# A change to a kernel

A Trainium2 kernel in Tile. Each change is traced through the code before it is run; then its result is given, and at the end why.

## The inputs

From the reference program:

~~~python
D_MODEL = 1024
BATCH = 1
SEQ = 1024
DEPTH = 1
SSD_D_INNER = 1024
SSD_HEAD_DIM = 64
SSD_HEADS = SSD_D_INNER // SSD_HEAD_DIM
SSD_GROUPS = 2
SSD_D_STATE = 128
SSD_CONV = 4
SSD_CHUNK = 128
SSD_CONV_DIM = SSD_D_INNER + 2 * SSD_GROUPS * SSD_D_STATE
SSD_NORM_EPS = 1e-5
DA_HEADS = 8
DA_HEAD_DIM = 64
DA_WIDTH = DA_HEADS * 2 * DA_HEAD_DIM
ROPE_THETA = 500000.0
ROPE_DIM = DA_HEAD_DIM // 4
Q_BLOCK = 128
SUBLN_EPS = 1e-5
D_FF = 2816
FFN_CONV = 3
N_BRANCH = 2
NORM_EPS = 1e-6
IN_SPLITS = (
    SSD_D_INNER,
    SSD_D_INNER + SSD_CONV_DIM,
    SSD_D_INNER + SSD_CONV_DIM + SSD_HEADS,
    SSD_D_INNER + SSD_CONV_DIM + SSD_HEADS + DA_WIDTH,
    SSD_D_INNER + SSD_CONV_DIM + SSD_HEADS + 2 * DA_WIDTH,
    SSD_D_INNER + SSD_CONV_DIM + SSD_HEADS + 3 * DA_WIDTH,
)
IN_WIDTH = SSD_D_INNER + SSD_CONV_DIM + SSD_HEADS + 3 * DA_WIDTH + N_BRANCH * D_MODEL
kernel_name = 'hybrid_ssd_diffattn_gated_convffn'
~~~

The reference program's inputs, by name, type and shape:

~~~text
x: float32 [1, 1024, 1024]
c: float32 [1, 1024]
w_ada: float32 [1, 1024, 6144]
b_ada: float32 [1, 6144]
pre_norm1_w: float32 [1, 1024]
w_in: float32 [1, 1024, 7696]
conv_ssd_w: float32 [1, 4, 1536]
conv_ssd_b: float32 [1, 1536]
dt_bias: float32 [1, 16]
a_log: float32 [1, 16]
d_skip: float32 [1, 16]
ssd_norm_w: float32 [1, 1024]
w_ssd_o: float32 [1, 1024, 1024]
lambda_q1: float32 [1, 64]
lambda_k1: float32 [1, 64]
lambda_q2: float32 [1, 64]
lambda_k2: float32 [1, 64]
subln_w: float32 [1, 128]
w_attn_o: float32 [1, 1024, 1024]
w_out: float32 [1, 1024, 1024]
post_norm1_w: float32 [1, 1024]
pre_norm2_w: float32 [1, 1024]
w_up: float32 [1, 1024, 5632]
conv_ffn_w: float32 [1, 3, 5632]
conv_ffn_b: float32 [1, 5632]
w_down: float32 [1, 2816, 1024]
post_norm2_w: float32 [1, 1024]
~~~

## The kernel

This version passes the check below. Parts that the changes do not touch are left out, as marked.

~~~python
import math
from contextlib import ExitStack
import numpy as np
import concourse.bass as bass
import concourse.tile as tile
from concourse import mybir
from concourse._compat import with_exitstack
F32 = mybir.dt.float32
F32R = mybir.dt.float32r
AF = mybir.ActivationFunctionType
ALU = mybir.AluOpType
AX = mybir.AxisListType
P = 128
D = 1024
S = 1024
HALF = 512
KD = D // P
NH = 16
NFF = 22
# ... lines 20 to 22 left out
V_B1S, V_B1C, V_PN1, V_CW, V_CB, V_SN, V_SUB, V_FW, V_FB = 0, 8, 16, 24, 72, 84, 92, 93, 225
NVEC = 269
R_DTB, R_AL, R_DS, R_LAM = 0, 16, 32, 48
NROW = 48 + 256
class Slots:
# ... lines 28 to 31 left out
    def get(self, name, dtype=F32, shape=(P, D)):
        k = self.free_list.pop(0)
        t = self.pool.tile(list(shape), dtype, tag=f"s{k}", name=name, bufs=1)
        self.of[id(t)] = (k, t)
        return t
    def put(self, *tiles):
        for t in tiles:
            k, _ = self.of.pop(id(t))
            self.free_list.append(k)
@with_exitstack
def kernel_body(ctx: ExitStack, tc: tile.TileContext, a: dict, out: bass.AP, dbg=None):
    nc = tc.nc
    V, A, G, T, SP = nc.vector, nc.scalar, nc.gpsimd, nc.tensor, nc.sync
    cp = ctx.enter_context(tc.tile_pool(name="cp", bufs=1))
    wp = ctx.enter_context(tc.tile_pool(name="wp", bufs=1))
    sp = ctx.enter_context(tc.tile_pool(name="sp", bufs=1))
    pp = ctx.enter_context(tc.tile_pool(name="pp", bufs=1, space=bass.MemoryType.PSUM))
    dp = ctx.enter_context(tc.tile_pool(name="dp", bufs=1, space=bass.MemoryType.DRAM))
    SL = Slots(sp, NSLOT)
    def const(name, shape, dtype=F32):
        return cp.tile(shape, dtype, tag=name, name=name)
    def ps_mm(name):
        return pp.tile([P, 2, HALF], F32, tag="mm", name=name, bufs=2)
    def ps_wa(name):
        return pp.tile([P, HALF], F32, tag="wa", name=name, bufs=2)
    def ps_wb(name):
        return pp.tile([P, HALF], F32, tag="wb", name=name, bufs=1)
    def ps_wc(name):
        return pp.tile([P, HALF], F32, tag="wc", name=name, bufs=1)
    def split(hi, lo, raw):
        A.activation(hi, raw, AF.Copy)
        V.tensor_tensor(lo, raw, hi.bitcast(F32), op=ALU.subtract)
    def load_block(ap, name):
        raw = wp.tile([P, KD, P], F32, tag="wraw", name=f"{name}_raw", bufs=3)
        SP.dma_start(raw.rearrange("p k c -> p (k c)"), ap)
        hi = wp.tile([P, KD, P], F32R, tag="whi", name=f"{name}_hi", bufs=4)
        lo = wp.tile([P, KD, P], F32R, tag="wlo", name=f"{name}_lo", bufs=4)
        split(hi, lo, raw)
        return hi, lo
    def load_moving(src, k0, nk, c0, w, name):
        raw = wp.tile([P, nk, w], F32, tag="wraw", name=f"{name}_raw", bufs=3)
        SP.dma_start(raw, src[k0 * P : (k0 + nk) * P, c0 : c0 + w].rearrange("(k p) c -> p k c", p=P))
        hi = wp.tile([P, nk, w], F32R, tag="whi", name=f"{name}_hi", bufs=4)
        lo = wp.tile([P, nk, w], F32R, tag="wlo", name=f"{name}_lo", bufs=4)
        split(hi, lo, raw)
        return hi, lo
    def mm3(ps, pairs):
        n = len(pairs)
        for i, ((lh, ll), (rh, rl)) in enumerate(pairs):
            T.matmul(ps, lh, rh, start=(i == 0), stop=False)
            T.matmul(ps, lh, rl, start=False, stop=False)
            T.matmul(ps, ll, rh, start=False, stop=(i == n - 1))
    def block_half(ps, w, x, half):
        mm3(ps, [((w[0][:, k, :], w[1][:, k, :]), (x[k][half][:, 0, :], x[k][half][:, 1, :])) for k in range(KD)])
    def new_hl(name):
        return SL.get(name, F32R, (P, 2, HALF))
# ... lines 88 to 99 stand in the diff
    SP.dma_start(tri, a["tri"])
    maskneg = const("maskneg", [P, P])
    SP.dma_start(maskneg, a["maskneg"])
    selr = const("selr", [32, NH])
# ... lines 104 to 179 stand in the diff
        A.activation(u, pf, AF.Identity, scale=cw[:, 3:4], bias=vec[:, V_CB + b : V_CB + b + 1])
        for d in (1, 2, 3):
            V.scalar_tensor_tensor(u[:, d:], pf[:, : S - d], cw[:, 3 - d : 4 - d], u[:, d:], op0=ALU.mult, op1=ALU.add)
        o = SL.get(f"xbcT{b}")
        A.activation(o, u, AF.Silu)
        xbcT.append(o)
    SL.put(*cu)
    xsT, BT, CT = xbcT[:8], xbcT[8:10], xbcT[10:12]
# ... lines 188 to 203 stand in the diff
    dtr, dt, la, acum, ea, cd, dte, sp0_ = (sm1[:, n] for n in range(8))
    acx = sm2[:, 0:256].rearrange("p (c h) -> p c h", c=8)
    sp1_ = sm2[:, 256:384]
# ... lines 207 to 213 stand in the diff
        for i in range(8):
            ps = ps_mm(f"z{c0}_{i}")[:, 0, :wdt]
            half, q = divmod(i, 4)
            tsl = slice(q * P, (q + 1) * P)
            mm3(ps, [((hT[k][half][:, 0, tsl], hT[k][half][:, 1, tsl]), (wz[k // 2][0][:, k % 2, :], wz[k // 2][1][:, k % 2, :])) for k in range(KD)])
            lo = 0
            if c0 == 0:
                lo = NH
                V.tensor_tensor(dtr[:, i, :], ps[:, :NH], rows[:, R_DTB : R_DTB + NH], op=ALU.add)
# ... lines 223 to 229 left out
    CH = 8 * NH
# ... lines 231 to 237 left out
    V.tensor_scalar(t1, t0, 2.0, None, op0=ALU.add)
    V.reciprocal(t1, t1)
    V.tensor_tensor(t0, t0, t1, op=ALU.mult)
    V.tensor_tensor(t1, t0, t0, op=ALU.mult)
    dtf = f(dt)
    V.tensor_scalar(dtf, t1, 2.0 / 15, 2.0 / 13, op0=ALU.mult, op1=ALU.add)
    for m in (11, 9, 7, 5, 3, 1):
        V.tensor_tensor(dtf, dtf, t1, op=ALU.mult)
        V.tensor_scalar(dtf, dtf, 2.0 / m, None, op0=ALU.add)
    V.tensor_tensor(dtf, dtf, t0, op=ALU.mult)
    V.scalar_tensor_tensor(dtf, x_, 0.0, dtf, op0=ALU.max, op1=ALU.add)
    A.activation(aexp, rows[:, R_AL : R_AL + NH], AF.Exp)
    V.scalar_tensor_tensor(la, dt, -1.0, aexp[:, None, :].broadcast_to([P, 8, NH]), op0=ALU.mult, op1=ALU.mult)
    pa = ps_wa("acum_ps")
    T.matmul(pa[:, :CH], tri, f(la), start=True, stop=True)
    T.matmul(pa[:, CH : 2 * CH], ones, f(la), start=True, stop=True)
    V.tensor_copy(f(acum), pa[:, :CH])
    A.activation(f(ea), f(acum), AF.Exp)
    A.activation(f(cd), pa[:, CH : 2 * CH], AF.Exp)
    V.tensor_tensor(f(dte), pa[:, CH : 2 * CH], f(acum), op=ALU.subtract)
    A.activation(f(dte), f(dte), AF.Exp)
    hi_r = hi_t
    V.tensor_copy(hi_r, acum)
    V.tensor_copy(acx[:, :, :NH], hi_r.bitcast(F32))
    V.tensor_tensor(acx[:, :, NH:], acum, hi_r.bitcast(F32), op=ALU.subtract)
    acT = SL.get("acT", F32R, (P, S))
    for half in range(2):
        pt = ps_wa(f"acT_ps{half}")
        for q in range(4):
            T.transpose(pt[:32, q * P : (q + 1) * P], acx[:, 4 * half + q, :], ident)
        V.tensor_copy(acT[:32, half * HALF : (half + 1) * HALF], pt[:32, :])
    SL.put(hi_t)
    dump("dt", dtf)
    dump("acum", f(acum))
    GW = HALF
    RH = NH // 2
# ... lines 274 to 279 stand in the diff
    zt = SL.get("zt")
    ssy = const("ssy", [P, 8, 2])
    v3 = lambda t: t.rearrange("p (h d) -> p h d", d=64)
    bc64 = lambda t: t[:, :, None].broadcast_to([P, RH, 64])
    for c in range(8):
        tok = slice(c * P, (c + 1) * P)
        y = yt[c % 2]
        SP.dma_start(zt, zd[c])
        for g in range(2):
            hs = slice(g * RH, (g + 1) * RH)
            gs = slice(g * GW, (g + 1) * GW)
# ... lines 291 to 298 stand in the diff
            T.matmul(pc[:, :P], BT[g][:, tok], CT[g][:, tok], start=True, stop=True)
            T.transpose(pc[:, P : 2 * P], BT[g][:, tok], ident)
            V.tensor_tensor(cbm[:, g, :], pc[:, :P], tri, op=ALU.mult)
            A.copy(btok[:, g, :], pc[:, P : 2 * P])
            for b4 in range(2):
                pb = ps_wa(f"pb{c}_{g}_{b4}")
                for r in range(4):
                    h = g * RH + 4 * b4 + r
# ... lines 307 to 315 stand in the diff
                T.matmul(py[:, r * 64 : (r + 1) * 64], M[g][:, r, :], xd[:, g * GW + r * 64 : g * GW + (r + 1) * 64], start=True, stop=True)
            V.tensor_tensor(y[:, gs], py, y[:, gs], op=ALU.add)
            pn, po = prev[c % 2], prev[(c + 1) % 2]
            if c > 0:
                pq = ps_wc(f"po{c}_{g}")
                T.matmul(pq, CT[g][:, tok], po[:, g, :], start=True, stop=True)
                V.tensor_tensor(v3(tt[:, gs]), v3(pq), bc64(ea[:, c, hs]), op=ALU.mult)
                G.tensor_tensor(y[:, gs], y[:, gs], tt[:, gs], op=ALU.add)
            if c < 7:
                pst = ps_wc(f"pst{c}_{g}")
                T.matmul(pst, btok[:, g, :], xdd[:, gs], start=True, stop=True)
                if c > 0:
                    G.tensor_tensor(v3(pn[:, g, :]), v3(po[:, g, :]), bc64(cd[:, c, hs]), op=ALU.mult)
                    V.tensor_tensor(pn[:, g, :], pst, pn[:, g, :], op=ALU.add)
                else:
                    A.copy(pn[:, g, :], pst)
        V.tensor_tensor(y, y, zt, op=ALU.mult)
        for g in range(2):
            A.activation(tt[:, g * GW : (g + 1) * GW], y[:, g * GW : (g + 1) * GW], AF.Square, accum_out=ssy[:, c, g : g + 1])
        rstd_of(ssy[:, c, :], ssy[:, c, :], 1.0 / (4 * GW), 1e-5)
# ... lines 336 to 342 stand in the diff
            ps = ps_mm(f"v{vh}_{i}")[:, 0, :]
# ... lines 344 to 363 stand in the diff
        for q in range(4):
            SP.dma_start(yr[q], yd[4 * half + q])
        for k in range(KD):
            ps = ps_wa(f"ytr{k}_{half}")
            for q in range(4):
                T.transpose(ps[:, q * P : (q + 1) * P], yr[q][:, k * P : (k + 1) * P], ident)
            nw = vec[:, V_SN + k : V_SN + k + 1]
# ... lines 371 to 378 stand in the diff
        w = load_block(a["w_ssd_o"][j], f"wso{j}")
        ps = ps_mm(f"so{j}")
        SP.dma_start(gth, gsd[j])
        for half in range(2):
            block_half(ps[:, half, :], w, yT, half)
# ... lines 384 to 404 stand in the diff
    lams = const("lams", [P, 2])
    nlam = const("nlam", [P, 1])
    rl = rows[:, R_LAM : R_LAM + 256].rearrange("p (a b d) -> p a b d", a=2, b=2)
    V.tensor_tensor(lamt, rl[:, :, 0, :], rl[:, :, 1, :], op=ALU.mult)
    V.reduce_sum(lams, lamt, axis=AX.X)
    A.activation(lams, lams, AF.Exp)
    V.tensor_tensor(nlam, lams[:, 1:2], lams[:, 0:1], op=ALU.subtract)
# ... lines 412 to 425 stand in the diff
    aTs = [SL.get(f"aT{i}", F32, (P, 2, 4, P)) for i in range(1)]
    osb = SL.get("osb", F32, (P, 2, 4, P))
# ... lines 428 to 433 stand in the diff
                ps = ps_wa(f"{wn}p{j}_{half}")
                block_half(ps, w, hT, half)
                A.activation(qf[:, half * HALF : (half + 1) * HALF], ps, AF.Copy, scale=0.125 if t == 0 else 1.0)
            V.stream_shuffle(sw, qf, perm)
# ... lines 438 to 444 stand in the diff
    coef = const("coef", [P, 2])
# ... lines 446 to 452 stand in the diff
                i = 4 * grp + qi
                L = (i + 1) * P
                bq = i % 2
                tsl = slice(i * P, (i + 1) * P)
                pr = pt_[bq]
                for s in range(2):
                    rsl = slice(64 * s, 64 * s + 64)
# ... lines 460 to 466 stand in the diff
                V.reciprocal(rsm[:, qi, :], ssum[:, bq, :])
                V.scalar_tensor_tensor(coef[:, bq : bq + 1], ssum[:, bq, 0:1], nlam, rsm[:, qi, 1:2], op0=ALU.mult, op1=ALU.mult)
                V.scalar_tensor_tensor(pr[0][:, :L], pr[1][:, :L], coef[:, bq : bq + 1], pr[0][:, :L], op0=ALU.mult, op1=ALU.add)
                for k0 in range(0, i + 1, 4):
                    nk = min(4, i + 1 - k0)
                    ptr = ps_wb(f"at{j}_{i}_{k0}")
                    at = aTs[0][:, (k0 // 4 + i) % 2]
                    for k in range(nk):
                        T.transpose(ptr[:, k * P : (k + 1) * P], pr[0][:, (k0 + k) * P : (k0 + k + 1) * P], ident)
# ... lines 476 to 482 stand in the diff
            V.tensor_tensor(sqt, rsm[:, :, 0], rsm[:, :, 0], op=ALU.mult)
            V.tensor_tensor(sqt, sqt, sso, op=ALU.mult)
            rstd_of(sqt, sqt, 1.0 / P, 1e-5)
            V.tensor_tensor(sqt, sqt, rsm[:, :, 0], op=ALU.mult)
            V.tensor_tensor(ob, po, sqt[:, :, None].broadcast_to([P, 4, P]), op=ALU.mult)
            ptr = ps_wb(f"ot{j}_{grp}")
            for qi in range(4):
                T.transpose(ptr[:, qi * P : (qi + 1) * P], ob[:, qi, :], ident)
            oe = osb[:, 1].rearrange("p q d -> p (q d)")
            A.activation(oe, ptr, AF.Copy, scale=subw)
            SP.dma_start(atd[j][:, grp * HALF : (grp + 1) * HALF], oe)
    def gate_att(j):
        w = load_block(a["w_gate"][8 + j], f"wga{j}")
        for half in range(2):
            ps = ps_wa(f"ga{j}_{half}")
            block_half(ps, w, hT, half)
# ... lines 499 to 510 stand in the diff
        for j in range(8):
            SP.dma_start(dbg["att"][j], atd[j])
    if dbg is not None and "ms" in dbg:
        for j in range(8):
            SP.dma_start(dbg["ms"][j], msd[j])
    oT = [[new_hl(f"oT{k}_{h}") for h in range(2)] for k in range(KD)]
    stg = [SL.get(f"stg{i}") for i in range(2)]
    for half in range(2):
# ... lines 519 to 522 left out
    mT = [[new_hl(f"mT{k}_{h}") for h in range(2)] for k in range(KD)]
    gth = SL.get("gth2")
    mst = SL.get("mst")
    mt = SL.get("mt")
    for j in range(8):
        w = load_block(a["w_attn_o"][j], f"wao{j}")
        ps = ps_mm(f"ao{j}")
        SP.dma_start(gth, gad[j])
        SP.dma_start(mst, msd[j])
        for half in range(2):
            block_half(ps[:, half, :], w, oT, half)
            hsl = slice(half * HALF, (half + 1) * HALF)
            V.scalar_tensor_tensor(mt[:, hsl], gth[:, hsl], 1.0, ps[:, half, :], op0=ALU.add, op1=ALU.mult)
            V.tensor_tensor(mt[:, hsl], mt[:, hsl], mst[:, hsl], op=ALU.add)
            split(mT[j][half][:, 0, :], mT[j][half][:, 1, :], mt[:, hsl])
# ... lines 538 to 550 stand in the diff
    rsm2 = const("rsm2", [P, 8])
    for half in range(2):
# ... lines 553 to 594 stand in the diff
                T.transpose(ps[:, q * P : (q + 1) * P], xr[q][:, k * P : (k + 1) * P], ident)
            A.copy(h2T[k][half][:, 0, :], ps)
# ... lines 597 to 603 stand in the diff
    for fb in range(NFF):
        g_ = ug[fb % 2]
        v_ = uv[0]
        for u, b in ((g_, fb), (v_, NFF + fb)):
            w = load_block(a["w_up"][b], f"wu{b}")
            ps = ps_mm(f"up{b}")
            for half in range(2):
                block_half(ps[:, half, :], w, h2T, half)
            pf = ps.rearrange("p h t -> p (h t)")
# ... lines 613 to 615 left out
                V.scalar_tensor_tensor(u[:, d:], pf[:, : S - d], fw[:, 2 - d : 3 - d], u[:, d:], op0=ALU.mult, op1=ALU.add)
        A.activation(g_, g_, AF.Gelu_apprx_tanh)
        V.tensor_tensor(g_, g_, v_, op=ALU.mult)
        gT[fb] = new_hl(f"gT{fb}")
        split(gT[fb][:, 0, :], gT[fb][:, 1, :], g_[:, :HALF])
        SP.dma_start(gd[fb], g_[:, HALF:])
    SL.put(*ug, *uv)
    for k in range(KD):
# ... lines 624 to 632 stand in the diff
    for half in range(2):
        if half == 1:
            old = gT
            gT = [None] * NFF
            for fb in range(NFF):
                SL.put(old[fb])
            for fb in range(NFF):
                gT[fb] = new_hl(f"gU{fb}")
                st = gst[:, fb % 2, :]
                SP.dma_start(st, gd[fb])
                split(gT[fb][:, 0, :], gT[fb][:, 1, :], st)
        for ch in range(2):
            if ch == 0:
                acs = [ps_wa(f"fx{half}_0"), ps_wa(f"fx{half}_1"), ps_wb(f"fx{half}_2"), ps_wc(f"fx{half}_3")]
# ... lines 647 to 677 stand in the diff
        w.reshape(8, 128, -1, 128).transpose(2, 1, 0, 3).reshape(w.shape[1] // 128, 128, 1024)
    )
    cols = lambda v: v.reshape(-1, 128).T
    w_in = f("w_in")
    z, xbc, dtc, q, k, v, gates = np.split(w_in, [1024, 2560, 2576, 3600, 4624, 5648], axis=1)
    b_ada = f("b_ada")
    taps = lambda w: w.reshape(w.shape[0], -1, 128).transpose(2, 1, 0).reshape(128, -1)
    vec = np.concatenate(
        [cols(b_ada[:1024]), cols(b_ada[1024:2048]), cols(f("pre_norm1_w")), taps(f("conv_ssd_w")), cols(f("conv_ssd_b")),
         cols(f("ssd_norm_w")), cols(f("subln_w")), taps(f("conv_ffn_w")), cols(f("conv_ffn_b"))], axis=1)
    rows = np.concatenate([f("dt_bias"), f("a_log"), f("d_skip"), f("lambda_q1"), f("lambda_k1"), f("lambda_q2"), f("lambda_k2")])[None]
    norms = np.stack([f("post_norm1_w"), f("pre_norm2_w"), f("pre_norm2_w"), f("post_norm2_w")])
# ... lines 690 to 693 left out
    ropc = np.ones((128, 1024), np.float32)
    rops = np.zeros((128, 1024), np.float32)
# ... lines 696 to 737 left out
~~~

## The check

Each version is built for the chip and then run in the instruction-level simulator with its race detector on. The run must end, and the outputs must be finite and agree with the reference within bounds. A version can fail by a data race, a semaphore race, a deadlock, NaN or inf, wrong values, a read of memory that it has not written, or a refusal by the build. The simulator fills memory that was never written with NaN and refuses most reads of bytes that still belong to an earlier tile. Tile gives a tile its slot at its first write; tiles of one tag take their slots in the order in which the code first writes them, while other ready work may be reordered; a deadlock over slots is found when the kernel is built.

## Change 1, to the kernel above

~~~diff
--- before.py
+++ after.py
@@ -88,12 +88,96 @@
     def dump(name, ap):
         if dbg is not None and name in dbg:
             SP.dma_start(dbg[name], ap)
+    cT = const("cT", [P, KD])
+    SP.dma_start(cT, a["cT"])
     ident = const("ident", [P, P])
     SP.dma_start(ident, a["ident"])
-    cT = const("cT", [P, KD])
-    SP.dma_start(cT, a["cT"])
     vec = const("vec", [P, NVEC])
     SP.dma_start(vec, a["vec"])
+    ones = const("ones", [P, P])
+    V.memset(ones, 1.0)
+    nhalf = const("nhalf", [P, 8])
+    V.memset(nhalf, -0.5)
+    def rstd_of(dst, ss, mean_scale, eps):
+        V.tensor_scalar(dst, ss, mean_scale, eps, op0=ALU.mult, op1=ALU.add)
+        G.tensor_tensor(dst, dst, nhalf[:, : dst.shape[-1]], op=ALU.pow)
+    scl = const("scl", [P, KD])
+    A.activation(scl, cT, AF.Silu)
+    xhT = [SL.get(f"xhT{k}") for k in range(KD)]
+    hT = [[new_hl(f"hT{k}_{h}") for h in range(2)] for k in range(KD)]
+    ss1 = const("ss1", [P, 8])
+    rs1 = const("rs1", [P, 8])
+    xts = [SL.get(f"xt{i}") for i in range(8)]
+    junk = SL.get("junk0")
+    adat = [SL.get(f"adat{i}", F32, (P, 4, 2, P)) for i in range(4)]
+    acc0 = [SL.get(f"acc0_{i}", F32, (P, 2, P)) for i in range(2)]
+    vev = SL.get("vev", F32, (P, 2, HALF))
+    sh1 = const("sh1", [P, KD])
+    a1 = const("a1", [P, KD])
+    def load_x(half):
+        for q in range(4):
+            i = 4 * half + q
+            SP.dma_start(xts[i], a["x"][i * P : (i + 1) * P, :])
+    def norm_x(half):
+        for q in range(4):
+            i = 4 * half + q
+            A.activation(junk, xts[i], AF.Square, accum_out=ss1[:, i : i + 1])
+        hs = slice(4 * half, 4 * half + 4)
+        rstd_of(rs1[:, hs], ss1[:, hs], 1.0 / D, 1e-6)
+        for q in range(4):
+            i = 4 * half + q
+            V.tensor_scalar(xts[i], xts[i], rs1[:, i : i + 1], None, op0=ALU.mult)
+    def load_mod(j):
+        for b in range(2):
+            for g in range(2):
+                SP.dma_start(
+                    adat[(2 * j + b) % 4][:, :, g, :],
+                    a["w_ada"][b * HALF : (b + 1) * HALF, g * D + j * P : g * D + (j + 1) * P].rearrange("(k p) c -> p k c", p=P),
+                )
+    def mod(j):
+        acc = acc0[j % 2]
+        for k in range(KD):
+            wt = adat[(2 * j + k // 4) % 4][:, k % 4]
+            if k == 0:
+                V.tensor_scalar(acc, wt, scl[:, 0:1], None, op0=ALU.mult)
+            else:
+                V.scalar_tensor_tensor(acc, wt, scl[:, k : k + 1], acc, op0=ALU.mult, op1=ALU.add)
+        mp = ps_wb(f"mod{j}")
+        for g in range(2):
+            T.matmul(mp[:, 2 * g : 2 * g + 2], acc[:, g, :], ones[:, 0:2], start=True, stop=True)
+        V.tensor_tensor(sh1[:, j : j + 1], mp[:, 0:1], vec[:, V_B1S + j : V_B1S + j + 1], op=ALU.add)
+        V.tensor_tensor(a1[:, j : j + 1], mp[:, 2:3], vec[:, V_B1C + j : V_B1C + j + 1], op=ALU.add)
+        V.scalar_tensor_tensor(a1[:, j : j + 1], a1[:, j : j + 1], 1.0, vec[:, V_PN1 + j : V_PN1 + j + 1], op0=ALU.add, op1=ALU.mult)
+    def make_h(k, half):
+        ps = ps_wc(f"xtr{k}_{half}")
+        for q in range(4):
+            T.transpose(ps[:, q * P : (q + 1) * P], xts[4 * half + q][:, k * P : (k + 1) * P], ident)
+        xh = xhT[k][:, half * HALF : (half + 1) * HALF]
+        A.activation(hT[k][half][:, 0, :], ps, AF.Identity, scale=a1[:, k : k + 1], bias=sh1[:, k : k + 1])
+        V.tensor_scalar(xh, ps, a1[:, k : k + 1], sh1[:, k : k + 1], op0=ALU.mult, op1=ALU.add)
+        V.tensor_tensor(hT[k][half][:, 1, :], xh, hT[k][half][:, 0, :].bitcast(F32), op=ALU.subtract)
+    load_x(0)
+    load_mod(0)
+    norm_x(0)
+    load_x(1)
+    norm_x(1)
+    w0 = [load_block(a["w_xbc"][0], "wx0"), load_block(a["w_xbc"][1], "wx1"), load_block(a["w_gate"][0], "wgs0")]
+    px0 = [ps_mm("xbc0"), ps_mm("xbc1")]
+    pg0 = [ps_wa("gs0_0"), ps_wa("gs0_1")]
+    for k in range(KD):
+        if k + 1 < KD:
+            load_mod(k + 1)
+        mod(k)
+        for half in range(2):
+            make_h(k, half)
+            for b in range(3):
+                o = px0[b][:, half, :] if b < 2 else pg0[half]
+                wh, wl = w0[b][0][:, k, :], w0[b][1][:, k, :]
+                xh_, xl_ = hT[k][half][:, 0, :], hT[k][half][:, 1, :]
+                T.matmul(o, wh, xh_, start=(k == 0), stop=False)
+                T.matmul(o, wh, xl_, start=False, stop=False)
+                T.matmul(o, wl, xh_, start=False, stop=(k == KD - 1))
+    SL.put(junk, *adat, *acc0, *xts, *xhT)
     rows = const("rows", [P, NROW])
     SP.dma_start(rows, a["rows"].broadcast_to([P, NROW]))
     tri = const("tri", [P, P])
@@ -104,76 +188,32 @@
     SP.dma_start(selr, a["sel"])
     sel = const("sel_r", [32, NH], F32R)
     V.tensor_copy(sel, selr)
-    ones = const("ones", [P, P])
-    V.memset(ones, 1.0)
-    nhalf = const("nhalf", [P, 8])
-    V.memset(nhalf, -0.5)
-    def rstd_of(dst, ss, mean_scale, eps):
-        V.tensor_scalar(dst, ss, mean_scale, eps, op0=ALU.mult, op1=ALU.add)
-        G.tensor_tensor(dst, dst, nhalf[:, : dst.shape[-1]], op=ALU.pow)
-    scl = const("scl", [P, KD])
-    A.activation(scl, cT, AF.Silu)
-    def ada_col(g, acc):
-        for k in range(KD):
-            wt = wp.tile([P, D], F32, tag="wraw", name=f"ada{g}_{k}", bufs=3)
-            SP.dma_start(wt, a["w_ada"][k * P : (k + 1) * P, g * D : (g + 1) * D])
-            if k == 0:
-                V.tensor_scalar(acc, wt, scl[:, 0:1], None, op0=ALU.mult)
-            else:
-                V.scalar_tensor_tensor(acc, wt, scl[:, k : k + 1], acc, op0=ALU.mult, op1=ALU.add)
-    acc_sh = SL.get("acc_sh")
-    acc_sc = SL.get("acc_sc")
-    ada_col(0, acc_sh)
-    ada_col(1, acc_sc)
-    xhT = [SL.get(f"xhT{k}") for k in range(KD)]
-    hT = [[new_hl(f"hT{k}_{h}") for h in range(2)] for k in range(KD)]
-    ss1 = const("ss1", [P, 8])
-    rs1 = const("rs1", [P, 8])
-    xts = [SL.get(f"xt{i}") for i in range(4)]
-    junk = SL.get("junk0")
+    zd = [dp.tile([P, D], F32, tag=f"zd{i}", name=f"zd{i}") for i in range(8)]
+    vd = [dp.tile([P, D], F32, tag=f"vd{i}", name=f"vd{i}") for i in range(8)]
+    yd = [dp.tile([P, D], F32, tag=f"yd{i}", name=f"yd{i}") for i in range(8)]
+    gsd = [dp.tile([P, S], F32, tag=f"gsd{j}", name=f"gsd{j}") for j in range(8)]
+    gad = [dp.tile([P, S], F32, tag=f"gad{j}", name=f"gad{j}") for j in range(8)]
+    msd = [dp.tile([P, S], F32, tag=f"msd{j}", name=f"msd{j}") for j in range(8)]
+    atd = [dp.tile([P, S], F32, tag=f"atd{j}", name=f"atd{j}") for j in range(8)]
+    x1d = [dp.tile([P, D], F32, tag=f"x1d{i}", name=f"x1d{i}") for i in range(8)]
+    gd = [dp.tile([P, HALF], F32, tag=f"gd{i}", name=f"gd{i}") for i in range(NFF)]
+    rowd = [dp.tile([1, D], F32, tag=f"rowd{i}", name=f"rowd{i}") for i in range(4)]
+    def gate_out(ps, half, dst):
+        e = vev[:, half, :]
+        A.activation(e, ps, AF.Tanh, scale=0.5)
+        SP.dma_start(dst[:, half * HALF : (half + 1) * HALF], e)
     for half in range(2):
-        for q in range(4):
-            i = 4 * half + q
-            SP.dma_start(xts[q], a["x"][i * P : (i + 1) * P, :])
-            A.activation(junk, xts[q], AF.Square, accum_out=ss1[:, i : i + 1])
-        hs = slice(4 * half, 4 * half + 4)
-        rstd_of(rs1[:, hs], ss1[:, hs], 1.0 / D, 1e-6)
-        for q in range(4):
-            i = 4 * half + q
-            V.tensor_scalar(xts[q], xts[q], rs1[:, i : i + 1], None, op0=ALU.mult)
-        for k in range(KD):
-            ps = ps_wa(f"xtr{k}_{half}")
-            for q in range(4):
-                T.transpose(ps[:, q * P : (q + 1) * P], xts[q][:, k * P : (k + 1) * P], ident)
-            A.copy(xhT[k][:, half * HALF : (half + 1) * HALF], ps)
-    mp = ps_wb("modps")
-    mpv = mp.rearrange("p (a j b) -> p a j b", a=2, b=2)
-    for t, acc in enumerate((acc_sh, acc_sc)):
-        for j in range(KD):
-            T.matmul(mpv[:, t, j, :], acc[:, j * P : (j + 1) * P], ones[:, 0:2], start=True, stop=True)
-    sh1 = const("sh1", [P, KD])
-    a1 = const("a1", [P, KD])
-    V.tensor_tensor(sh1, mpv[:, 0, 0:KD, 0], vec[:, V_B1S : V_B1S + KD], op=ALU.add)
-    V.tensor_tensor(a1, mpv[:, 1, 0:KD, 0], vec[:, V_B1C : V_B1C + KD], op=ALU.add)
-    V.scalar_tensor_tensor(a1, a1, 1.0, vec[:, V_PN1 : V_PN1 + KD], op0=ALU.add, op1=ALU.mult)
-    for half in range(2):
-        for k in range(KD):
-            xs_ = xhT[k][:, half * HALF : (half + 1) * HALF]
-            A.activation(hT[k][half][:, 0, :], xs_, AF.Identity, scale=a1[:, k : k + 1], bias=sh1[:, k : k + 1])
-            V.tensor_scalar(xs_, xs_, a1[:, k : k + 1], sh1[:, k : k + 1], op0=ALU.mult, op1=ALU.add)
-            V.tensor_tensor(hT[k][half][:, 1, :], xs_, hT[k][half][:, 0, :].bitcast(F32), op=ALU.subtract)
-    SL.put(acc_sh, acc_sc, junk, *xts, *xhT)
-    if dbg is not None and "hT" in dbg:
-        for k in range(KD):
-            for h in range(2):
-                SP.dma_start(dbg["hT"][k, h], hT[k][h].bitcast(F32))
+        gate_out(pg0[half], half, gsd[0])
     cu = [SL.get(f"cu{i}") for i in range(2)]
     xbcT = []
     for b in range(12):
-        w = load_block(a["w_xbc"][b], f"wx{b}")
-        ps = ps_mm(f"xbc{b}")
-        for half in range(2):
-            block_half(ps[:, half, :], w, hT, half)
+        if b < 2:
+            ps = px0[b]
+        else:
+            w = load_block(a["w_xbc"][b], f"wx{b}")
+            ps = ps_mm(f"xbc{b}")
+            for half in range(2):
+                block_half(ps[:, half, :], w, hT, half)
         pf = ps.rearrange("p h t -> p (h t)")
         u = cu[b % 2]
         cw = vec[:, V_CW + 4 * b : V_CW + 4 * b + 4]
@@ -188,16 +228,6 @@
     if dbg is not None and "xbcT" in dbg:
         for b in range(12):
             SP.dma_start(dbg["xbcT"][b], xbcT[b])
-    zd = [dp.tile([P, D], F32, tag=f"zd{i}", name=f"zd{i}") for i in range(8)]
-    vd = [dp.tile([P, D], F32, tag=f"vd{i}", name=f"vd{i}") for i in range(8)]
-    yd = [dp.tile([P, D], F32, tag=f"yd{i}", name=f"yd{i}") for i in range(8)]
-    gsd = [dp.tile([P, S], F32, tag=f"gsd{j}", name=f"gsd{j}") for j in range(8)]
-    gad = [dp.tile([P, S], F32, tag=f"gad{j}", name=f"gad{j}") for j in range(8)]
-    msd = [dp.tile([P, S], F32, tag=f"msd{j}", name=f"msd{j}") for j in range(8)]
-    atd = [dp.tile([P, S], F32, tag=f"atd{j}", name=f"atd{j}") for j in range(8)]
-    x1d = [dp.tile([P, D], F32, tag=f"x1d{i}", name=f"x1d{i}") for i in range(8)]
-    gd = [dp.tile([P, HALF], F32, tag=f"gd{i}", name=f"gd{i}") for i in range(NFF)]
-    rowd = [dp.tile([1, D], F32, tag=f"rowd{i}", name=f"rowd{i}") for i in range(4)]
     sm1 = SL.get("sm1", F32, (P, 8, 8, NH))
     sm2 = SL.get("sm2", F32, (P, 1024))
     hi_t = SL.get("hi_t", F32R, (P, 8, NH))
@@ -207,7 +237,6 @@
     cbm = sm2[:, 384:640].rearrange("p (g l) -> p g l", g=2)
     btok = sm2[:, 640:896].rearrange("p (g l) -> p g l", g=2)
     ev = [SL.get(f"ev{i}", F32, (P, 2, HALF)) for i in range(2)]
-    vev = [SL.get(f"vev{i}", F32, (P, 2, HALF)) for i in range(1)]
     n_ev = 0
     for c0, wdt in ((0, 346), (346, 346), (692, 348)):
         wz = [load_moving(a["w_zdt"], 2 * kp, 2, c0, wdt, f"wz{c0}_{kp}") for kp in range(4)]
@@ -274,6 +303,7 @@
     yt = [SL.get(f"yt{i}") for i in range(2)]
     xd = SL.get("xd")
     xdd = SL.get("xdd")
+    xtk = SL.get("xtk")
     M = [SL.get(f"M{g}", F32, (P, RH, P)) for g in range(2)]
     prev = [SL.get(f"prev{i}", F32, (P, 2, GW)) for i in range(2)]
     tt = SL.get("tt")
@@ -291,8 +321,9 @@
             px = ps_wa(f"px{c}_{g}")
             for j in range(4):
                 T.transpose(px[:, j * P : (j + 1) * P], xsT[4 * g + j][:, tok], ident)
-            V.tensor_tensor(v3(y[:, gs]), v3(px), bc64(rows[:, R_DS + g * RH : R_DS + (g + 1) * RH]), op=ALU.mult)
-            V.tensor_tensor(v3(xd[:, gs]), v3(px), bc64(dt[:, c, hs]), op=ALU.mult)
+            A.copy(xtk[:, gs], px)
+            V.tensor_tensor(v3(xd[:, gs]), v3(xtk[:, gs]), bc64(dt[:, c, hs]), op=ALU.mult)
+            G.tensor_tensor(v3(y[:, gs]), v3(xtk[:, gs]), bc64(rows[:, R_DS + g * RH : R_DS + (g + 1) * RH]), op=ALU.mult)
             if c < 7:
                 G.tensor_tensor(v3(xdd[:, gs]), v3(xd[:, gs]), bc64(dte[:, c, hs]), op=ALU.mult)
             pc = ps_wa(f"pc{c}_{g}")
@@ -307,9 +338,9 @@
                     T.matmul(pb[:, r * P : (r + 1) * P], sel[:, h : h + 1].broadcast_to([32, P]), acT[:32, tok], start=True, stop=True)
                 for r in range(4):
                     h = g * RH + 4 * b4 + r
-                    V.tensor_scalar(M[g][:, 4 * b4 + r, :], pb[:, r * P : (r + 1) * P], acum[:, c, h : h + 1], 0.0, op0=ALU.subtract, op1=ALU.min)
+                    A.activation(M[g][:, 4 * b4 + r, :], pb[:, r * P : (r + 1) * P], AF.Relu, scale=-1.0, bias=acum[:, c, h : h + 1])
                 mv = M[g][:, 4 * b4 : 4 * b4 + 4, :]
-                A.activation(mv, mv, AF.Exp)
+                A.activation(mv, mv, AF.Exp, scale=-1.0)
                 V.tensor_tensor(mv, mv, cbm[:, g : g + 1, :].broadcast_to([P, 4, P]), op=ALU.mult)
             py = ps_wb(f"py{c}_{g}")
             for r in range(RH):
@@ -336,7 +367,7 @@
         for g in range(2):
             V.tensor_scalar(y[:, g * GW : (g + 1) * GW], y[:, g * GW : (g + 1) * GW], ssy[:, c, g : g + 1], 0.5, op0=ALU.mult, op1=ALU.mult)
         SP.dma_start(yd[c], y)
-    SL.put(*yt, xd, xdd, *M, *prev, tt, zt, acT, sm1, sm2, *xbcT)
+    SL.put(*yt, xd, xdd, xtk, *M, *prev, tt, zt, acT, sm1, sm2, *xbcT)
     for vh in range(2):
         wv = [load_moving(a["w_v"], 2 * kp, 2, vh * HALF, HALF, f"wv{vh}_{kp}") for kp in range(4)]
         for i in range(8):
@@ -344,20 +375,45 @@
             half, q = divmod(i, 4)
             tsl = slice(q * P, (q + 1) * P)
             mm3(ps, [((hT[k][half][:, 0, tsl], hT[k][half][:, 1, tsl]), (wv[k // 2][0][:, k % 2, :], wv[k // 2][1][:, k % 2, :])) for k in range(KD)])
-            e = vev[0][:, i % 2, :]
+            e = vev[:, i % 2, :]
             A.copy(e, ps)
             SP.dma_start(vd[i][:, vh * HALF : (vh + 1) * HALF], e)
-    def gate_block(j, wname, dst):
-        w = load_block(a["w_gate"][j], f"{wname}{j}")
-        return w
-    for j in range(8):
+    acc = SL.get("acc_r")
+    adas = [SL.get(f"adas{i}") for i in range(2)]
+    def ada_unit(u):
+        r, k = divmod(u, KD)
+        g = r + 2
+        wt = adas[u % 2]
+        SP.dma_start(wt, a["w_ada"][k * P : (k + 1) * P, g * D : (g + 1) * D])
+        if k == 0:
+            V.tensor_scalar(acc, wt, scl[:, 0:1], None, op0=ALU.mult)
+        else:
+            V.scalar_tensor_tensor(acc, wt, scl[:, k : k + 1], acc, op0=ALU.mult, op1=ALU.add)
+        if k < KD - 1:
+            return
+        brow = adas[0]
+        SP.dma_start(brow, a["b_ada"][0:1, g * D : (g + 1) * D].broadcast_to([P, D]))
+        if g != 3:
+            SP.dma_start(adas[1], a["norms"][r : r + 1, :].broadcast_to([P, D]))
+        for half in range(2):
+            pr = ps_wb(f"adar{g}_{half}")
+            hsl = slice(half * HALF, (half + 1) * HALF)
+            T.matmul(pr, ones, acc[:, hsl], start=True, stop=True)
+            V.tensor_tensor(brow[:, hsl], pr, brow[:, hsl], op=ALU.add)
+        if g != 3:
+            V.scalar_tensor_tensor(brow, brow, 1.0 if g == 4 else 0.0, adas[1], op0=ALU.add, op1=ALU.mult)
+        SP.dma_start(rowd[r], brow[0:1, :])
+    n_ada = 0
+    for j in range(1, 8):
         w = load_block(a["w_gate"][j], f"wgs{j}")
         ps = ps_mm(f"gs{j}")
         for half in range(2):
             block_half(ps[:, half, :], w, hT, half)
-            e = vev[0][:, half, :]
-            A.activation(e, ps[:, half, :], AF.Tanh, scale=0.5)
-            SP.dma_start(gsd[j][:, half * HALF : (half + 1) * HALF], e)
+            gate_out(ps[:, half, :], half, gsd[j])
+        if j >= 4:
+            for _ in range(2):
+                ada_unit(n_ada)
+                n_ada += 1
     yT = [[new_hl(f"yT{k}_{h}") for h in range(2)] for k in range(KD)]
     yr = [SL.get(f"yr{i}") for i in range(4)]
     for half in range(2):
@@ -371,8 +427,6 @@
             A.activation(yT[k][half][:, 0, :], ps, AF.Copy, scale=nw)
             V.scalar_tensor_tensor(yT[k][half][:, 1, :], ps, nw, yT[k][half][:, 0, :].bitcast(F32), op0=ALU.mult, op1=ALU.subtract)
     SL.put(*yr)
-    acc = SL.get("acc_r")
-    brow = SL.get("brow")
     gth = SL.get("gth")
     mout = SL.get("mout")
     for j in range(8):
@@ -384,21 +438,11 @@
             hsl = slice(half * HALF, (half + 1) * HALF)
             V.scalar_tensor_tensor(mout[:, hsl], gth[:, hsl], 1.0, ps[:, half, :], op0=ALU.add, op1=ALU.mult)
         SP.dma_start(msd[j], mout)
-    for r, g in enumerate((2, 3, 4, 5)):
-        ada_col(g, acc)
-        for half in range(2):
-            pr = ps_wb(f"adar{g}_{half}")
-            hsl = slice(half * HALF, (half + 1) * HALF)
-            T.matmul(pr, ones, acc[:, hsl], start=True, stop=True)
-            if half == 0:
-                SP.dma_start(brow, a["b_ada"][0:1, g * D : (g + 1) * D].broadcast_to([P, D]))
-            V.tensor_tensor(brow[:, hsl], pr, brow[:, hsl], op=ALU.add)
-        if g != 3:
-            nrm = gth
-            SP.dma_start(nrm, a["norms"][r : r + 1, :].broadcast_to([P, D]))
-            V.scalar_tensor_tensor(brow, brow, 1.0 if g == 4 else 0.0, nrm, op0=ALU.add, op1=ALU.mult)
-        SP.dma_start(rowd[r], brow[0:1, :])
-    SL.put(acc, brow, gth, mout, *vev)
+        for _ in range(3):
+            ada_unit(n_ada)
+            n_ada += 1
+    assert n_ada == 32
+    SL.put(acc, *adas, gth, mout, vev)
     for k in range(KD):
         SL.put(*yT[k])
     lamt = const("lamt", [P, 2, 64])
@@ -412,14 +456,16 @@
     V.tensor_scalar(nlam, nlam, -LAM_INIT, None, op0=ALU.add)
     subw = const("subw", [P, 1])
     V.tensor_scalar(subw, vec[:, V_SUB : V_SUB + 1], 1.0 - LAM_INIT, None, op0=ALU.mult)
-    vt = [SL.get(f"vt{i}") for i in range(8)]
-    for i in range(8):
-        SP.dma_start(vt[i], vd[i])
+    vt = [SL.get(f"vt{i}", F32, (P, 8, P)) for i in range(2)]
     ropc = SL.get("ropc")
     rops = SL.get("rops")
     SP.dma_start(ropc, a["ropc"])
     SP.dma_start(rops, a["rops"])
-    qk = [[SL.get(f"qk{s}_{t}", F32R) for t in range(4)] for s in range(2)]
+    qst = [[SL.get(f"qst{b}_{s}", F32R) for s in range(2)] for b in range(2)]
+    kst = [[SL.get(f"kst{b}_{s}", F32R) for s in range(2)] for b in range(2)]
+    klo = [SL.get(f"klo{b}", F32R) for b in range(2)]
+    thi = SL.get("thi", F32R)
+    tlo = SL.get("tlo", F32R)
     qf = SL.get("qf")
     sw = SL.get("sw")
     pt_ = [[SL.get(f"p{b}_{s}") for s in range(2)] for b in range(2)]
@@ -428,6 +474,9 @@
     gev = SL.get("gev", F32, (P, 2, HALF))
     perm = [(i + 8) % 16 if i < 16 else i for i in range(32)]
     def qk_pair(j):
+        b = j % 2
+        for kt in range(8):
+            SP.dma_start(vt[b][:, kt, :], vd[kt][:, j * P : (j + 1) * P])
         for t, wn in enumerate(("w_q", "w_k")):
             w = load_block(a[wn][j], f"{wn}{j}")
             for half in range(2):
@@ -438,7 +487,17 @@
             G.tensor_tensor(qf, qf, ropc, op=ALU.mult)
             V.tensor_tensor(sw, sw, rops, op=ALU.mult)
             V.tensor_tensor(qf, qf, sw, op=ALU.add)
-            split(qk[j % 2][2 * t], qk[j % 2][2 * t + 1], qf)
+            if t == 0:
+                split(thi, tlo, qf)
+                SP.dma_start(qst[b][0][0:64, :].bitcast(F32), thi[0:64, :].bitcast(F32))
+                SP.dma_start(qst[b][0][64:128, :].bitcast(F32), tlo[0:64, :].bitcast(F32))
+                SP.dma_start(qst[b][1][64:128, :].bitcast(F32), thi[64:128, :].bitcast(F32))
+                SP.dma_start(qst[b][1][0:64, :].bitcast(F32), tlo[64:128, :].bitcast(F32))
+            else:
+                split(thi, klo[b], qf)
+                for s in range(2):
+                    SP.dma_start(kst[b][s][0:64, :].bitcast(F32), thi[64 * s : 64 * s + 64, :].bitcast(F32))
+                    SP.dma_start(kst[b][s][64:128, :].bitcast(F32), thi[64 * s : 64 * s + 64, :].bitcast(F32))
     ssum = const("ssum", [P, 2, 2])
     nmx = const("nmx", [P, 2, 2])
     rsm = const("rsm", [P, 4, 2])
@@ -446,7 +505,7 @@
     sso = const("sso", [P, 4])
     sqt = const("sqt", [P, 4])
     def attend(j):
-        qh, ql, kh, kl = qk[j % 2]
+        qs_, ks_, kl = qst[j % 2], kst[j % 2], klo[j % 2]
         for grp in range(2):
             po = ps_wc(f"o{j}_{grp}").rearrange("p (q d) -> p q d", d=P)
             for qi in range(4):
@@ -460,7 +519,8 @@
                     sc = ps_mm(f"sc{j}_{i}_{s}").rearrange("p h t -> p (h t)")
                     for n0 in range(0, L, HALF):
                         n1 = min(L, n0 + HALF)
-                        mm3(sc[:, n0:n1], [((qh[rsl, tsl], ql[rsl, tsl]), (kh[rsl, n0:n1], kl[rsl, n0:n1]))])
+                        T.matmul(sc[:, n0:n1], qs_[s][:, tsl], ks_[s][:, n0:n1], start=True, stop=False)
+                        T.matmul(sc[:, n0:n1], qs_[s][rsl, tsl], kl[rsl, n0:n1], start=False, stop=True)
                     V.tensor_tensor(sc[:, i * P : L], sc[:, i * P : L], maskneg, op=ALU.add)
                     V.reduce_max(nmx[:, bq, s : s + 1], sc[:, :L], axis=AX.X, negate=True)
                     A.activation(pr[s][:, :L], sc[:, :L], AF.Exp, bias=nmx[:, bq, s : s + 1], accum_out=ssum[:, bq, s : s + 1])
@@ -476,7 +536,7 @@
                     A.copy(at[:, :nk].rearrange("p k q -> p (k q)"), ptr[:, : nk * P])
                     for k in range(nk):
                         kt = k0 + k
-                        T.matmul(po[:, qi, :], at[:, k, :], vt[kt][:, j * P : (j + 1) * P], start=(kt == 0), stop=(kt == i))
+                        T.matmul(po[:, qi, :], at[:, k, :], vt[j % 2][:, kt, :], start=(kt == 0), stop=(kt == i))
             ob = osb[:, 0]
             for qi in range(4):
                 A.activation(ob[:, qi, :], po[:, qi, :], AF.Square, accum_out=sso[:, qi : qi + 1])
@@ -499,12 +559,14 @@
             A.activation(gev[:, half, :], ps, AF.Tanh, scale=0.5)
             SP.dma_start(gad[j][:, half * HALF : (half + 1) * HALF], gev[:, half, :])
     qk_pair(0)
+    ga = {2: (0,), 3: (1,), 4: (2,), 5: (3,), 6: (4,), 7: (5, 6, 7)}
     for j in range(8):
         attend(j)
         if j < 7:
             qk_pair(j + 1)
-        gate_att(j)
-    SL.put(*vt, ropc, rops, *qk[0], *qk[1], qf, sw, *pt_[0], *pt_[1], *aTs, osb, gev)
+        for t in ga.get(j, ()):
+            gate_att(t)
+    SL.put(*vt, ropc, rops, *qst[0], *qst[1], *kst[0], *kst[1], *klo, thi, tlo, qf, sw, *pt_[0], *pt_[1], *aTs, osb, gev)
     for k in range(KD):
         SL.put(*hT[k])
     if dbg is not None and "att" in dbg:
@@ -538,13 +600,20 @@
     SL.put(*stg, gth, mst, mt)
     for k in range(KD):
         SL.put(*oT[k])
+    wo = [[None] * 4 for _ in range(2)]
+    for kp in range(4):
+        wo[0][kp] = load_moving(a["w_out"], 2 * kp, 2, 0, HALF, f"wo0_{kp}")
+    for kp in range(4):
+        raw = wp.tile([P, 2, HALF], F32, tag="wraw", name=f"wo1_{kp}_raw", bufs=3)
+        SP.dma_start(raw, a["w_out"][2 * kp * P : (2 * kp + 2) * P, HALF:].rearrange("(k p) c -> p k c", p=P))
+        wo[1][kp] = (new_hl(f"wo1_{kp}_hi"), new_hl(f"wo1_{kp}_lo"))
+        split(*wo[1][kp], raw)
     g1r = SL.get("g1r")
     sh2r = SL.get("sh2r")
     a2r = SL.get("a2r")
     for t, r in ((g1r, 0), (sh2r, 1), (a2r, 2)):
         SP.dma_start(t, rowd[r].broadcast_to([P, D]))
     h2T = [[None, None] for k in range(KD)]
-    mix0 = [SL.get(f"mix0_{i}", F32, (P, 2, HALF)) for i in range(2)]
     xr = [SL.get(f"xr{i}") for i in range(4)]
     tm = SL.get("tm")
     ssm = const("ssm", [P, 8, 2])
@@ -553,42 +622,25 @@
         for k in range(KD):
             h2T[k][half] = new_hl(f"h2T{k}_{half}")
         for q in range(4):
-            SP.dma_start(xr[q], a["x"][(4 * half + q) * P : (4 * half + q + 1) * P, :])
-        for ch in range(2):
-            if ch == 0:
-                acs = [ps_wa(f"mx{half}_0"), ps_wa(f"mx{half}_1"), ps_wb(f"mx{half}_2"), ps_wc(f"mx{half}_3")]
-            else:
-                mmx = [ps_mm(f"my{half}_{i}") for i in range(2)]
-                acs = [mmx[i // 2][:, i % 2, :] for i in range(4)]
-            for kp in range(4):
-                wo = load_moving(a["w_out"], 2 * kp, 2, ch * HALF, HALF, f"wo{half}_{ch}_{kp}")
-                for q in range(4):
-                    tsl = slice(q * P, (q + 1) * P)
-                    for kk in range(2):
-                        k = 2 * kp + kk
-                        m = mT[k][half]
-                        T.matmul(acs[q], m[:, 0, tsl], wo[0][:, kk, :], start=(k == 0), stop=False)
-                        T.matmul(acs[q], m[:, 0, tsl], wo[1][:, kk, :], start=False, stop=False)
-                        T.matmul(acs[q], m[:, 1, tsl], wo[0][:, kk, :], start=False, stop=(k == KD - 1))
-            for q in range(4):
-                i = 4 * half + q
-                A.activation(tm[:, :HALF], acs[q], AF.Square, accum_out=ssm[:, i, ch : ch + 1])
-                if ch == 0:
-                    A.copy(mix0[q // 2][:, q % 2, :], acs[q])
-        for q in range(4):
             i = 4 * half + q
+            tsl = slice(q * P, (q + 1) * P)
             x1 = xr[q]
+            SP.dma_start(x1, a["x"][i * P : (i + 1) * P, :])
+            ps = ps_mm(f"mix{i}")
+            for ch in range(2):
+                mm3(ps[:, ch, :], [((mT[k][half][:, 0, tsl], mT[k][half][:, 1, tsl]), (wo[ch][k // 2][0][:, k % 2, :], wo[ch][k // 2][1][:, k % 2, :])) for k in range(KD)])
+                A.activation(tm[:, ch * HALF : (ch + 1) * HALF], ps[:, ch, :], AF.Square, accum_out=ssm[:, i, ch : ch + 1])
+            pf = ps.rearrange("p h t -> p (h t)")
             V.tensor_tensor(rsm2[:, i : i + 1], ssm[:, i, 0:1], ssm[:, i, 1:2], op=ALU.add)
             rstd_of(rsm2[:, i : i + 1], rsm2[:, i : i + 1], 1.0 / (4 * D), 1e-6)
             V.tensor_scalar(rsm2[:, i : i + 1], rsm2[:, i : i + 1], 0.5, None, op0=ALU.mult)
-            V.scalar_tensor_tensor(tm[:, :HALF], mix0[q // 2][:, q % 2, :], rsm2[:, i : i + 1], g1r[:, :HALF], op0=ALU.mult, op1=ALU.mult)
-            V.scalar_tensor_tensor(tm[:, HALF:], acs[q], rsm2[:, i : i + 1], g1r[:, HALF:], op0=ALU.mult, op1=ALU.mult)
+            V.scalar_tensor_tensor(tm, pf, rsm2[:, i : i + 1], g1r, op0=ALU.mult, op1=ALU.mult)
             V.tensor_tensor(x1, x1, tm, op=ALU.add)
             SP.dma_start(x1d[i], x1)
             A.activation(tm, x1, AF.Square, accum_out=ssm[:, i, 0:1])
             rstd_of(rsm2[:, i : i + 1], ssm[:, i, 0:1], 1.0 / D, 1e-6)
             V.scalar_tensor_tensor(x1, x1, rsm2[:, i : i + 1], a2r, op0=ALU.mult, op1=ALU.mult)
-            G.tensor_tensor(x1, x1, sh2r, op=ALU.add)
+            V.tensor_tensor(x1, x1, sh2r, op=ALU.add)
         for k in range(KD):
             ps = ps_wa(f"h2tr{k}_{half}")
             for q in range(4):
@@ -597,7 +649,9 @@
             V.tensor_tensor(h2T[k][half][:, 1, :], ps, h2T[k][half][:, 0, :].bitcast(F32), op=ALU.subtract)
         for k in range(KD):
             SL.put(mT[k][half])
-    SL.put(*mix0, *xr, tm, g1r, sh2r, a2r)
+    SL.put(*xr, tm, g1r, sh2r, a2r)
+    for kp in range(4):
+        SL.put(*wo[1][kp])
     gT = [None] * NFF
     ug = [SL.get(f"ug{i}") for i in range(2)]
     uv = [SL.get(f"uv{i}") for i in range(1)]
@@ -624,9 +678,9 @@
         SL.put(*h2T[k])
     g2r = SL.get("g2r")
     SP.dma_start(g2r, rowd[3].broadcast_to([P, D]))
-    f0 = [SL.get(f"f0_{i}", F32, (P, 2, HALF)) for i in range(2)]
-    x1r = [SL.get(f"x1r{i}") for i in range(2)]
-    tf = SL.get("tf")
+    fo = [SL.get(f"fo{i}") for i in range(4)]
+    x1r = [SL.get(f"x1r{i}") for i in range(4)]
+    tf = SL.get("tf", F32, (P, HALF))
     gst = SL.get("gst", F32, (P, 2, HALF))
     ssf = const("ssf", [P, 8, 2])
     rsf = const("rsf", [P, 8])
@@ -647,31 +701,37 @@
             else:
                 mmx = [ps_mm(f"fy{half}_{i}") for i in range(2)]
                 acs = [mmx[i // 2][:, i % 2, :] for i in range(4)]
+            last = half == 1 and ch == 1
+            wd = {}
+            sched = []
             for kp in range(NFF // 2):
-                wd = load_moving(a["w_down"], 2 * kp, 2, ch * HALF, HALF, f"wd{half}_{ch}_{kp}")
-                for q in range(4):
-                    tsl = slice(q * P, (q + 1) * P)
-                    for kk in range(2):
-                        k = 2 * kp + kk
-                        T.matmul(acs[q], gT[k][:, 0, tsl], wd[0][:, kk, :], start=(k == 0), stop=False)
-                        T.matmul(acs[q], gT[k][:, 0, tsl], wd[1][:, kk, :], start=False, stop=False)
-                        T.matmul(acs[q], gT[k][:, 1, tsl], wd[0][:, kk, :], start=False, stop=(k == NFF - 1))
+                if not last or kp < NFF // 2 - 3:
+                    sched += [(kp, q) for q in range(4)]
+            if last:
+                sched += [(kp, q) for q in range(4) for kp in range(NFF // 2 - 3, NFF // 2)]
+            for kp, q in sched:
+                if kp not in wd:
+                    wd[kp] = load_moving(a["w_down"], 2 * kp, 2, ch * HALF, HALF, f"wd{half}_{ch}_{kp}")
+                tsl = slice(q * P, (q + 1) * P)
+                for kk in range(2):
+                    k = 2 * kp + kk
+                    wh, wl = wd[kp][0][:, kk, :], wd[kp][1][:, kk, :]
+                    T.matmul(acs[q], gT[k][:, 0, tsl], wh, start=(k == 0), stop=False)
+                    T.matmul(acs[q], gT[k][:, 0, tsl], wl, start=False, stop=False)
+                    T.matmul(acs[q], gT[k][:, 1, tsl], wh, start=False, stop=(k == NFF - 1))
+            csl = slice(ch * HALF, (ch + 1) * HALF)
             for q in range(4):
                 i = 4 * half + q
-                A.activation(tf[:, :HALF], acs[q], AF.Square, accum_out=ssf[:, i, ch : ch + 1])
+                A.activation(tf, acs[q], AF.Square, accum_out=ssf[:, i, ch : ch + 1])
+                V.tensor_tensor(fo[q][:, csl], acs[q], g2r[:, csl], op=ALU.mult)
                 if ch == 0:
-                    A.copy(f0[q // 2][:, q % 2, :], acs[q])
-        for q in range(4):
-            i = 4 * half + q
-            x1 = x1r[q % 2]
-            SP.dma_start(x1, x1d[i])
-            r_ = rsf[:, i : i + 1]
-            V.tensor_tensor(r_, ssf[:, i, 0:1], ssf[:, i, 1:2], op=ALU.add)
-            rstd_of(r_, r_, 1.0 / D, 1e-6)
-            V.scalar_tensor_tensor(tf[:, :HALF], f0[q // 2][:, q % 2, :], r_, g2r[:, :HALF], op0=ALU.mult, op1=ALU.mult)
-            V.scalar_tensor_tensor(tf[:, HALF:], acs[q], r_, g2r[:, HALF:], op0=ALU.mult, op1=ALU.mult)
-            V.tensor_tensor(x1, x1, tf, op=ALU.add)
-            SP.dma_start(out[i * P : (i + 1) * P, :], x1)
+                    SP.dma_start(x1r[q], x1d[i])
+                    continue
+                r_ = rsf[:, i : i + 1]
+                V.tensor_tensor(r_, ssf[:, i, 0:1], ssf[:, i, 1:2], op=ALU.add)
+                rstd_of(r_, r_, 1.0 / D, 1e-6)
+                V.scalar_tensor_tensor(fo[q], fo[q], r_, x1r[q], op0=ALU.mult, op1=ALU.add)
+                SP.dma_start(out[i * P : (i + 1) * P, :], fo[q])
 def host_arrays(i):
     f = lambda n: np.ascontiguousarray(i[n])[0]
     blocks = lambda w: np.ascontiguousarray(
~~~

### Trace

1. Hunks in order.
- Setup: `ones`, `nhalf`, `rstd_of`, `scl` move up. `xts` becomes 8 slots. New: `adat` (4), `acc0` (2), an early `vev`. The column modulation is done per block j. The k loop fuses `mod`, `make_h`, xbc blocks 0 and 1 and gate block 0, using tags mm, wa, wb and wc.
- DRAM tiles move up, `gate_out` is new, and the xbc loop reuses `px0`.
- SSD: new `xtk`; decay through Relu and Exp with scale -1.
- Gate loop is `range(1, 8)`; `ada_unit` is spread over two loops with `adas`.
- Attention: `vt` is 2 tiles; `qst` and `kst` are filled by DMA, `klo`, `thi` and `tlo` by `split`; two matmuls replace three; `ga` schedules the gates.
- Output projection: `wo` is resident, one mm tile per token block, and `sh2r` is added on V.
- Down projection: `sched`, `fo`, four `x1r`, half-width `tf`.

2. Does the slot list run dry? NSLOT is left out, so old and new peaks are compared. Old attention: hT 16, vt 8, rope 2, qk 8, qf/sw 2, p 4, aTs/osb/gev 3, which is 43.
- New start: xhT 8, hT 16, xts 8, junk 1, adat 4, acc0 2, vev 1 = 40.
- New SSD: hT 16, xbcT 12, sm 2, acT 1, yt 2, xd/xdd/xtk 3, M 2, prev 2, tt/zt 2, vev 1 = 43. The release of `ev` stands in unseen lines. Were it held for ever, both sums would rise by 2.
- yT phase: 16+16+4+3+1 = 40. New attention: 39. Output projection: mT 16, wo[1] 8, h2T 8, rows 3, xr 4, tm 1 = 40. FFN: 41, as before.
The new peak equals a count already reached. Every new shape is at most 4096 bytes: adat is 4·2·128·4 = 4096.

3. Fused loop, modulation. `load_mod(0)` fills adat 0 and 1. At k=0 `load_mod(1)` fills 2 and 3, and `mod(0)` reads `(0 + k // 4) % 4`, that is 0 and 1. At k=3 it reads 2,3 while block 4 goes to 0,1. At k=7 nothing is loaded and 2,3 are read. Row b·512+(k%4)·128+p pairs with `scl[:, k]`, correct. `acc[:, g, :]` against `ones[:, 0:2]` gives the per-column sum; columns 0 and 2 feed `sh1` and `a1`. The second start in the bank clears bits only, and the first pair is already complete, so its data stays.

4. Fused loop, PSUM. Tag mm holds px0 (4 banks), wa pg0 (2), wb `mod`, wc `xtr`: 8 banks. Could interleaved groups clear each other? `px0[b][:, half, :]` is 512 fp32, a whole bank, and each `pg0[half]` is its own bank; start occurs only at k=0 and stop at k=7. The next mm tile, xbc2, comes after the conv reads of px0 in code order; the next wa tile comes after `gate_out`. No slot cycle. Weights: three of four whi/wlo buffers are held, and no other load sits inside the loop.

5. Are `make_h` inputs written? `norm_x(0)` and `norm_x(1)` cover xts 0 to 7, `ident` is loaded before, and `mod(k)` writes column k. A writes hi as F32R from PSUM, V writes `xh` and then the difference. Any small rounding difference between the two engines is absorbed by lo.

6. Gate 0 is written to both halves of `gsd[0]` by the early calls, and j=1..7 follow. `rows` is loaded after the loop and first read in the z loop. Unseen lines 223 to 229 might name `vev`; they cannot be checked here.

7. SSD. The new G instruction reads only `xtk` and `rows`, both SBUF, which respects the PSUM ban. Decay: Relu(acum − pb) = −min(pb − acum, 0), and Exp with scale −1 restores the old value. The bias is a [P,1] fp32 operand.

8. `ada_unit` count: j=4..7 gives 8, then 8·3 = 24, total 32, matching the assert. u=7: wt is adas[1]; the V read precedes the norms DMA into it; `brow` is adas[0], last read at u=6. r=0,2,3 take norms rows 0,2,3, as before. u=8 reloads adas[0] after the `rowd` store in program order, and Tile orders that pair. `acc` is written at k=0 before use.

9. Attention operands. qst[0] = [hi(0:64); lo(0:64)], kst[0] = hi(0:64) twice: a K=128 product gives hi·hi + lo·hi. The second matmul, rsl=0:64, gives hi·klo. For s=1, qst[1] has lo in rows 0:64 and hi in rows 64:128, and rsl=64:128 picks hi with `klo[64:128]`. All 128 partitions are written. `thi` is rewritten for t=1 after its DMAs read it, which is a tracked dependency.

10. Are those DMAs legal? The Trainium skill's DMA page says a float32r destination always casts, and a cast is GpSimd only; here both sides carry `.bitcast(F32)`, so it is a plain copy on SP. The bytes were rounded by `split`. Whether the build demands a rounding producer right before an F32R matmul, the Trainium skill does not say. This remains the main doubt.

11. Row tiles in one bank: the K=128 matmul and then K=64 at row 0 or 64. The PSUM page's collision concerns different row tiles of one tiling mode. Here the full-array matmul covers the rows of the second, and the TensorE page has matmuls complete in program order. s=0 and s=1 have separate PSUM tiles. No definite collision follows.

12. `vt`: attend(0) reads vt[0], then qk_pair(1) fills vt[1], and qk_pair(2) refills vt[0] after attend(0); eight kt slices cover the tile. `ga` lists 0..7 once each, all before hT is put.

13. Output projection: wo[0] holds four whi and four wlo; wo[1] sits in slots and only borrows wraw. No other weight load occurs until w_up, after the last use. `pf` spans two banks of one mm tile. tm is fully overwritten after both squares. xr[q] keeps h2 until the transposes. mT halves are put after their reads.

14. Down projection, last pass: kp 0..7 over q, then for q=0 kp 8,9,10, and so on. Three buffers are held out of four. Start at k=0 and stop at k=21 hold for every q. At ch=0 `fo` left and x1r are filled; at ch=1 `fo` right, then fo·r + x1r, equal to the old formula. Squares still use raw `acs`. fo is rewritten in half 1 after the output DMA, a tracked hazard.

15. Weighing: no index, slot or bank check failed. The riskiest new access is the F32R matmul on DMA-assembled `qst`/`kst`, closed as to dtype and coverage by the four `qst` copies and the `kst` copies with `bitcast(F32)`. A build refusal there is the leading alternative; next comes the row-tile mixing. The forecast is a pass.

Verdict before the run: it passes the check (chance of passing: 76 in 100).

### Result

The version passed the check.

## Why change 1 passed

A near version produced NaN or inf:

~~~text
NonfiniteError: dt.float32@pb0_1_1_2209_set+256:[[512, 128], [1, 128]]_acted has 286 nonfinite elements, 1.74560546875%
~~~

From that version to this one:

~~~diff
--- before.py
+++ after.py
@@ -235,5 +235,4 @@
     acx = sm2[:, 0:256].rearrange("p (c h) -> p c h", c=8)
     sp1_ = sm2[:, 256:384]
-    nacum = sm2[:, 896:1024].rearrange("p (c h) -> p c h", c=8)
     cbm = sm2[:, 384:640].rearrange("p (g l) -> p g l", g=2)
     btok = sm2[:, 640:896].rearrange("p (g l) -> p g l", g=2)
@@ -283,5 +282,4 @@
     T.matmul(pa[:, CH : 2 * CH], ones, f(la), start=True, stop=True)
     V.tensor_copy(f(acum), pa[:, :CH])
-    V.tensor_scalar(f(nacum), pa[:, :CH], -1.0, None, op0=ALU.mult)
     A.activation(f(ea), f(acum), AF.Exp)
     A.activation(f(cd), pa[:, CH : 2 * CH], AF.Exp)
@@ -341,7 +339,8 @@
                 for r in range(4):
                     h = g * RH + 4 * b4 + r
-                    A.activation(M[g][:, 4 * b4 + r, :], pb[:, r * P : (r + 1) * P], AF.Exp, bias=nacum[:, c, h : h + 1])
+                    A.activation(M[g][:, 4 * b4 + r, :], pb[:, r * P : (r + 1) * P], AF.Relu, scale=-1.0, bias=acum[:, c, h : h + 1])
                 mv = M[g][:, 4 * b4 : 4 * b4 + 4, :]
-                V.scalar_tensor_tensor(mv, mv, 1.0, cbm[:, g : g + 1, :].broadcast_to([P, 4, P]), op0=ALU.min, op1=ALU.mult)
+                A.activation(mv, mv, AF.Exp, scale=-1.0)
+                V.tensor_tensor(mv, mv, cbm[:, g : g + 1, :].broadcast_to([P, 4, P]), op=ALU.mult)
             py = ps_wb(f"py{c}_{g}")
             for r in range(RH):
~~~

The rule comes from the message: the simulator counts nonfinite elements in an activation's own result, before any later clamp.

For head h, `pb` carries cumulative decay along its columns and `acum[:, c, h : h + 1]` carries it per partition. The decay terms are negative, so `acum` falls with position. In the half that the triangular mask removes, `pb - acum` is positive and can exceed the exponent's range.

The passing version computes `AF.Relu, scale=-1.0, bias=acum[...]`, which gives max(acum − pb, 0). Then `AF.Exp, scale=-1.0` sees an argument of at most zero, so each result is at most 1. The multiply by `cbm` then zeroes the masked half. Where pb is at most acum, the relevant half, the value is unchanged. The earlier kernel had the same protection: `ALU.subtract` followed by `ALU.min` with 0.0, before Exp.

The near version applied `AF.Exp, bias=nacum[...]` directly to `pb` and clamped only afterwards with `op0=ALU.min`. Its message names `pb0_1_1`: 286 of 128·128 = 16384 elements are nonfinite, which is 1.7456 percent. Offset 256 likely means r = 2, so h = 14. A later min would turn +inf into 1; that outcome on a chip is not run.

The trace in hindsight. Step 7 decided it: "Relu(acum − pb) = −min(pb − acum, 0)" is right, and it shows the argument clamped before Exp. It never asks what the masked half would do unclamped, so the overflow risk is closed only by equality with the old formula.

Step 2 is false in "New attention: 39". The count is hT 16, vt 2, rope 2, qst 4, kst 4, klo 2, thi/tlo 2, qf/sw 2, p 4, aTs/osb/gev 3 = 41, still below 43.

Step 10's doubt about an F32R matmul on DMA-filled tiles is settled for build and simulator. Step 11's row-tile question is settled only for the simulator. Step 6 left `vev` in unseen lines open, and step 2 left the release of `ev` open.

To carry over. When a masked decay moves its clamp relative to an exponential, check the range of the exponential's argument in the masked half too: the simulator rejects inf at the activation that makes it, even if the next line would clamp it.
